# Rebalancing the input projection between phases, and turning 16 more expert blocks during the output projection

A Trainium2 kernel in raw Bass, reviewed for correctness before it was run.

## The reference

~~~python
import jax
import jax.numpy as jnp
from jax import lax
import numpy as np
D_MODEL = 2048
BATCH = 1
SEQ = 512
DEPTH = 1
SB_HEADS = 16
SB_HEAD_DIM = 64
SB_WIDTH = SB_HEADS * SB_HEAD_DIM
SB_BLOCK = 128
RWKV_HEADS = 16
RWKV_HEAD_DIM = 64
RWKV_WIDTH = RWKV_HEADS * RWKV_HEAD_DIM
DECAY_LORA = 64
ICLR_LORA = 64
GATE_LORA = 160
N_SHIFT_MIX = 6
GN_EPS = 64e-5
IN_COLS = 3 * SB_WIDTH + 4 * RWKV_WIDTH + 2 * D_MODEL
IN_SPLITS = (SB_WIDTH, 2 * SB_WIDTH, 3 * SB_WIDTH,
             3 * SB_WIDTH + RWKV_WIDTH, 3 * SB_WIDTH + 2 * RWKV_WIDTH,
             3 * SB_WIDTH + 3 * RWKV_WIDTH, 3 * SB_WIDTH + 4 * RWKV_WIDTH,
             3 * SB_WIDTH + 4 * RWKV_WIDTH + D_MODEL)
PEER_HEADS = 8
PEER_TOPK = 16
N_KEYS = 128
N_EXPERTS = N_KEYS * N_KEYS
PEER_KEY_DIM = 256
PEER_CHUNK = 128
PLE_DIM = 256
LN_EPS = 1e-5
DEEPNORM_ALPHA = (2 * DEPTH) ** 0.25
DEEPNORM_BETA = (8 * DEPTH) ** -0.25
kernel_name = 'hybrid_stickbreak_rwkv7_peer_block'
def _layer_norm(x, g, b):
    xf = x.astype(jnp.float32)
    mu = jnp.mean(xf, axis=-1, keepdims=True)
    var = jnp.mean(jnp.square(xf - mu), axis=-1, keepdims=True)
    return ((xf - mu) * lax.rsqrt(var + LN_EPS) * g + b).astype(x.dtype)
def _shift_lerp(z, mu):
    prev = jnp.pad(z, ((0, 0), (1, 0), (0, 0)))[:, :-1]
    return z + (prev - z) * mu
def _stick_breaking_attention(q, k, v):
    b, t, h, dh = q.shape
    n_blocks = t // SB_BLOCK
    scale = dh ** -0.5
    q_blocks = q.reshape(b, n_blocks, SB_BLOCK, h, dh).transpose(1, 0, 3, 2, 4)
    k_t = k.transpose(0, 2, 1, 3)
    v_t = v.transpose(0, 2, 1, 3)
    key_pos = jnp.arange(t)
    starts = jnp.arange(n_blocks) * SB_BLOCK
    def block(args):
        q_blk, start = args
        z = jnp.einsum('bhqd,bhkd->bhqk', q_blk, k_t).astype(jnp.float32) * scale
        q_pos = start + jnp.arange(SB_BLOCK)
        causal = key_pos[None, :] < q_pos[:, None]
        log_keep = jnp.where(causal, jax.nn.log_sigmoid(-z), 0.0)
        log_later = lax.cumsum(log_keep, axis=3, reverse=True) - log_keep
        w = jnp.where(causal, jnp.exp(jax.nn.log_sigmoid(z) + log_later), 0.0)
        return jnp.einsum('bhqk,bhkd->bhqd', w.astype(v_t.dtype), v_t)
    out = lax.map(block, (q_blocks, starts))
    return out.transpose(1, 0, 3, 2, 4).reshape(b, t, h * dh)
def _rwkv7_scan(r, log_w, k, v, a_vec, b_vec):
    bsz, _, h, n = r.shape
    def step(state, inp):
        r_t, lw_t, k_t, v_t, a_t, b_t = inp
        sa = jnp.einsum('bhvk,bhk->bhv', state, a_t)
        state = (state * jnp.exp(lw_t)[:, :, None, :]
                 + sa[..., None] * b_t[:, :, None, :]
                 + v_t[..., None] * k_t[:, :, None, :])
        return state, jnp.einsum('bhvk,bhk->bhv', state, r_t)
    xs = tuple(z.astype(jnp.float32).transpose(1, 0, 2, 3) for z in (r, log_w, k, v, a_vec, b_vec))
    _, y = lax.scan(step, jnp.zeros((bsz, h, n, n), jnp.float32), xs)
    return y.transpose(1, 0, 2, 3)
def _rwkv7_time_mix(r_in, k_in, v_in, c_in, mu, w0, w_lora1, w_lora2, a0, a_lora1, a_lora2,
                    g_lora1, g_lora2, k_k, k_a, r_k, lnx_w, lnx_b):
    bsz, t, _ = r_in.shape
    def heads(z):
        return z.reshape(bsz, t, RWKV_HEADS, RWKV_HEAD_DIM)
    r = _shift_lerp(r_in, mu[0])
    k = _shift_lerp(k_in, mu[1])
    v = _shift_lerp(v_in, mu[2])
    xw = _shift_lerp(c_in, mu[3])
    xa = _shift_lerp(c_in, mu[4])
    xg = _shift_lerp(c_in, mu[5])
    w = -jax.nn.softplus(-(w0 + jnp.tanh(xw @ w_lora1) @ w_lora2)) - 0.5
    log_decay = -jnp.exp(w.astype(jnp.float32))
    a = jax.nn.sigmoid(a0 + (xa @ a_lora1) @ a_lora2)
    g = jax.nn.sigmoid(xg @ g_lora1) @ g_lora2
    kk = heads(k * k_k).astype(jnp.float32)
    kk = kk / jnp.maximum(jnp.sqrt(jnp.sum(kk * kk, axis=-1, keepdims=True)), 1e-12)
    k = k * (1.0 + (a - 1.0) * k_a)
    rh, kh, vh, ah = heads(r), heads(k), heads(v), heads(a)
    y = _rwkv7_scan(rh, heads(log_decay), kh, vh, -kk, kk * ah)
    mean = jnp.mean(y, axis=-1, keepdims=True)
    var = jnp.mean(jnp.square(y - mean), axis=-1, keepdims=True)
    y = ((y - mean) * lax.rsqrt(var + GN_EPS)).reshape(bsz, t, RWKV_WIDTH) * lnx_w + lnx_b
    bonus = jnp.sum(rh * kh * r_k, axis=-1, keepdims=True) * vh
    y = y.astype(r_in.dtype) + bonus.reshape(bsz, t, RWKV_WIDTH)
    return y * g
def _peer_ffn(x, w_q, sub_keys, expert_u, expert_v):
    bsz, t, d = x.shape
    q = (x @ w_q).reshape(bsz, t, PEER_HEADS, 2, PEER_KEY_DIM // 2)
    s = jnp.einsum('bthcd,cnd->bthcn', q, sub_keys).astype(jnp.float32)
    top_s, top_i = lax.top_k(s, PEER_TOPK)
    cand_s = top_s[..., 0, :, None] + top_s[..., 1, None, :]
    cand_i = top_i[..., 0, :, None] * N_KEYS + top_i[..., 1, None, :]
    cand_s = cand_s.reshape(bsz, t, PEER_HEADS, PEER_TOPK * PEER_TOPK)
    cand_i = cand_i.reshape(bsz, t, PEER_HEADS, PEER_TOPK * PEER_TOPK)
    best_s, best_pos = lax.top_k(cand_s, PEER_TOPK)
    expert_idx = jnp.take_along_axis(cand_i, best_pos, axis=-1)
    gate = jax.nn.softmax(best_s, axis=-1)
    n_chunks = (bsz * t) // PEER_CHUNK
    n_sel = PEER_HEADS * PEER_TOPK
    xs = x.reshape(n_chunks, PEER_CHUNK, d)
    idx = expert_idx.reshape(n_chunks, PEER_CHUNK, n_sel)
    gs = gate.reshape(n_chunks, PEER_CHUNK, n_sel).astype(x.dtype)
    def chunk(args):
        xc, ic, gc = args
        u = jnp.take(expert_u, ic, axis=0)
        act = jax.nn.gelu(jnp.einsum('cd,cjd->cj', xc, u), approximate=False) * gc
        return jnp.einsum('cj,cjd->cd', act, jnp.take(expert_v, ic, axis=0))
    return lax.map(chunk, (xs, idx, gs)).reshape(bsz, t, d)
def setup_inputs(seed: int = 0) -> dict:
    key = jax.random.key(seed)
    ks = jax.random.split(key, 32)
    f32 = jnp.float32
    L = DEPTH
    def nrm(k, shape, scale):
        return jax.random.normal(k, shape, f32) * scale
    return {
        'x': nrm(ks[0], (BATCH, SEQ, D_MODEL), 1.0),
        'p': nrm(ks[1], (DEPTH, BATCH, SEQ, PLE_DIM), 1.0),
        'w_in': nrm(ks[2], (L, D_MODEL, IN_COLS), D_MODEL ** -0.5),
        'rwkv_mu': jax.random.uniform(ks[3], (L, N_SHIFT_MIX, RWKV_WIDTH), f32),
        'rwkv_w0': jax.random.uniform(ks[4], (L, RWKV_WIDTH), f32, -2.0, 1.0),
        'rwkv_w_lora1': nrm(ks[5], (L, RWKV_WIDTH, DECAY_LORA), RWKV_WIDTH ** -0.5),
        'rwkv_w_lora2': nrm(ks[6], (L, DECAY_LORA, RWKV_WIDTH), 0.1 * DECAY_LORA ** -0.5),
        'rwkv_a0': nrm(ks[7], (L, RWKV_WIDTH), 0.1),
        'rwkv_a_lora1': nrm(ks[8], (L, RWKV_WIDTH, ICLR_LORA), RWKV_WIDTH ** -0.5),
        'rwkv_a_lora2': nrm(ks[9], (L, ICLR_LORA, RWKV_WIDTH), 0.5 * ICLR_LORA ** -0.5),
        'rwkv_g_lora1': nrm(ks[10], (L, RWKV_WIDTH, GATE_LORA), RWKV_WIDTH ** -0.5),
        'rwkv_g_lora2': nrm(ks[11], (L, GATE_LORA, RWKV_WIDTH), GATE_LORA ** -0.5),
        'rwkv_k_k': 0.85 + nrm(ks[12], (L, RWKV_WIDTH), 0.05),
        'rwkv_k_a': 1.0 + nrm(ks[13], (L, RWKV_WIDTH), 0.05),
        'rwkv_r_k': nrm(ks[14], (L, RWKV_HEADS, RWKV_HEAD_DIM), 0.1),
        'rwkv_lnx_w': 1.0 + nrm(ks[15], (L, RWKV_WIDTH), 0.02),
        'rwkv_lnx_b': nrm(ks[16], (L, RWKV_WIDTH), 0.02),
        'w_up_a': nrm(ks[17], (L, SB_WIDTH, D_MODEL), SB_WIDTH ** -0.5),
        'w_up_b': nrm(ks[18], (L, RWKV_WIDTH, D_MODEL), RWKV_WIDTH ** -0.5),
        'w_o': nrm(ks[19], (L, D_MODEL, D_MODEL), DEEPNORM_BETA * D_MODEL ** -0.5),
        'ln1_w': 1.0 + nrm(ks[20], (L, D_MODEL), 0.02),
        'ln1_b': nrm(ks[21], (L, D_MODEL), 0.02),
        'peer_w_q': nrm(ks[22], (L, D_MODEL, PEER_HEADS * PEER_KEY_DIM), D_MODEL ** -0.5),
        'peer_sub_keys': nrm(ks[23], (L, 2, N_KEYS, PEER_KEY_DIM // 2), (PEER_KEY_DIM // 2) ** -0.5),
        'peer_u': nrm(ks[24], (L, N_EXPERTS, D_MODEL), D_MODEL ** -0.5),
        'peer_v': nrm(ks[25], (L, N_EXPERTS, D_MODEL), DEEPNORM_BETA),
        'ple_w_gate': nrm(ks[26], (L, D_MODEL, D_MODEL), D_MODEL ** -0.5),
        'ple_w_proj': nrm(ks[27], (L, PLE_DIM, D_MODEL), DEEPNORM_BETA * PLE_DIM ** -0.5),
        'ln2_w': 1.0 + nrm(ks[28], (L, D_MODEL), 0.02),
        'ln2_b': nrm(ks[29], (L, D_MODEL), 0.02),
    }
def reference(x, p, w_in, rwkv_mu, rwkv_w0, rwkv_w_lora1, rwkv_w_lora2, rwkv_a0, rwkv_a_lora1,
              rwkv_a_lora2, rwkv_g_lora1, rwkv_g_lora2, rwkv_k_k, rwkv_k_a, rwkv_r_k, rwkv_lnx_w,
              rwkv_lnx_b, w_up_a, w_up_b, w_o, ln1_w, ln1_b, peer_w_q, peer_sub_keys, peer_u, peer_v,
              ple_w_gate, ple_w_proj, ln2_w, ln2_b):
    bsz, t, _ = x.shape
    for i in range(DEPTH):
        proj = x @ w_in[i]
        sb_q, sb_k, sb_v, rw_r, rw_k, rw_v, rw_c, gate_a, gate_b = jnp.split(proj, IN_SPLITS, axis=-1)
        y_a = _stick_breaking_attention(
            sb_q.reshape(bsz, t, SB_HEADS, SB_HEAD_DIM),
            sb_k.reshape(bsz, t, SB_HEADS, SB_HEAD_DIM),
            sb_v.reshape(bsz, t, SB_HEADS, SB_HEAD_DIM)) @ w_up_a[i]
        y_b = _rwkv7_time_mix(
            rw_r, rw_k, rw_v, rw_c, rwkv_mu[i], rwkv_w0[i], rwkv_w_lora1[i], rwkv_w_lora2[i],
            rwkv_a0[i], rwkv_a_lora1[i], rwkv_a_lora2[i], rwkv_g_lora1[i], rwkv_g_lora2[i],
            rwkv_k_k[i], rwkv_k_a[i], rwkv_r_k[i], rwkv_lnx_w[i], rwkv_lnx_b[i]) @ w_up_b[i]
        mixed = (jax.nn.sigmoid(gate_a) * y_a + jax.nn.sigmoid(gate_b) * y_b) @ w_o[i]
        x = _layer_norm(DEEPNORM_ALPHA * x + mixed, ln1_w[i], ln1_b[i])
        ffn = _peer_ffn(x, peer_w_q[i], peer_sub_keys[i], peer_u[i], peer_v[i])
        ple = jax.nn.sigmoid(x @ ple_w_gate[i]) * (p[i] @ ple_w_proj[i])
        x = _layer_norm(DEEPNORM_ALPHA * x + ffn + ple, ln2_w[i], ln2_b[i])
    return x
_drawn_inputs = setup_inputs
def setup_inputs(seed=0):
    import zlib
    import numpy as np
    out = dict(_drawn_inputs(seed))
    spreads = {}
    factors = {'rwkv_w_lora1': 4.77,
     'rwkv_w_lora2': 4.732,
     'rwkv_k_k': 4.881,
     'rwkv_lnx_w': 3.706,
     'rwkv_lnx_b': 4.149,
     'ln2_w': 2.735,
     'ln2_b': 2.851}
    for name, (base, spread) in spreads.items():
        noise = np.random.default_rng([zlib.crc32(name.encode()), seed]).standard_normal(out[name].shape)
        drawn = base * np.exp(spread * noise) if base else spread * noise
        out[name] = jnp.asarray(drawn.astype(out[name].dtype))
    for name, factor in factors.items():
        out[name] = (out[name] * factor).astype(out[name].dtype)
    return out
~~~

## The kernel before

This version passed the check below.

Parts that the change does not touch are left out, as marked.

~~~python
import itertools
import math
from contextlib import ExitStack
import concourse.bass as bass
from concourse import mybir
P = 128
T = 512
D = 2048
KT = D // P
NB = T // P
IN_COLS = 11264
F32 = mybir.dt.float32
F32R = mybir.dt.float32r
U32 = mybir.dt.uint32
ALU = mybir.AluOpType
ACT = mybir.ActivationFunctionType
AX = mybir.AxisListType.X
def semaphores(nc, ctx, prefix):
    made = []
    def sem(name):
        made.append(nc.alloc_semaphore(prefix + name))
        return made[-1]
# ... lines 23 to 27 left out
class Steps:
    def __init__(self, eng_sem, first, names):
        self.sem, self.first, self.names = eng_sem, first, names.split()
    def at(self, turn, name):
        return turn * len(self.names) + (self.first + self.names.index(name) + 1)
    def end(self, turns):
        return self.first + turns * len(self.names)
class Turn:
    def __init__(self, eng, steps, turn):
        self.eng, self.steps, self.turn, self.n = eng, steps, turn, 0
    def mark(self, name, ins):
        assert self.steps.names[self.n] == name, (self.steps.names[self.n], name)
        self.n += 1
        return ins.then_inc(self.steps.sem, 1)
    def then(self, name, ins):
        self.mark(name, ins)
        self.eng.wait_ge(self.steps.sem, self.steps.at(self.turn, name))
class Setup:
    def __init__(self, pool, sem):
# ... lines 47 to 52 left out
        self.step(self.pool.memset(tile, value))
    def keep(self, tile, op, pattern, channel, fill, base=0):
        self.step(self.pool.affine_select(out=tile, in_=tile, compare_op=op, fill=fill, base=base,
                                          pattern=pattern, channel_multiplier=channel))
    def identity(self, ident):
        self.fill(ident[:, :], 0.0)
        self.keep(ident[:, :], ALU.not_equal, [[-1, P]], 1, 1.0)
def split(act, dve, part, whole, hi, lo, done):
    if part == "hi":
        return act.activation(hi, whole, ACT.Copy).then_inc(done, 1)
    return dve.tensor_tensor(lo, whole, hi.bitcast(F32), ALU.subtract).then_inc(done, 1)
def product(pe, out, lhs, rhs, first, last):
    for n, (a, b) in enumerate(((0, 0), (0, 1), (1, 0))):
        mm = pe.matmul(out, lhs[a], rhs[b], start=(first and n == 0), stop=(last and n == 2))
    return mm
LATE = 2 * KT
TURNED = IN_COLS // P - LATE
def turn_view(expert_u):
    return expert_u.rearrange("o (b g i) (a j) -> (o b) a i g j", g=4, i=32, a=4)
def turn(dve, out, raw, q):
    return dve.transpose(out.rearrange("p c (g i) -> p g c i", i=32),
                         raw[:, :, q * P:(q + 1) * P].rearrange("p g (c i) -> p g c i", i=32))
def project_in(nc, x, w_in, proj_t, expert_u, turned_d, xt):
    GW = 256
    NQ = TURNED
    Q = 4
    xv = x.rearrange("o (n p) d -> p (o n) d", p=P)
    wv = w_in.rearrange("o (k p) (g c) -> g p (o k) c", p=P, c=GW)
    ov = proj_t.rearrange("(g b p) t -> g p b t", b=2, p=P)
    with ExitStack() as ctx:
        sem = semaphores(nc, ctx, "a_")
        def sb(name, shape, dt=F32):
            return ctx.enter_context(nc.sbuf_tensor("a_" + name, shape, dt))
        ident = sb("ident", [P, P])
        xin = sb("xin", [P, NB, D])
        u_raw = [xin[:, r, :].rearrange("p (g f) -> p g f", g=4) for r in range(2)]
        u_turn = [xin[:, 2 + r, :].rearrange("p (c e) -> p c e", e=P) for r in range(2)]
        raw = [sb(f"raw{u}", [P, KT, GW]) for u in range(2)]
        w = [[sb(f"w{s}{r}", [P, KT, P], F32R) for r in range(4)] for s in range(2)]
        ob = [sb(f"ob{u}", [P, 2, T]) for u in range(2)]
        ps = ctx.enter_context(nc.psum_tensor("a_ps", [P, 8, T], F32))
# ... lines 94 to 99 left out
        stored = [sem(f"stored{u}") for u in range(2)]
        u_in, u_stored = [sem(f"u_in{r}") for r in range(2)], [sem(f"u_stored{r}") for r in range(2)]
        u_turned = sem("u_turned")
        block = ctx.enter_context(nc.Block())
        uv = turn_view(expert_u)
        def looped(eng, before, step):
            before()
            with eng.Fori(0, NQ // 4 - 1) as i:
                for s in range(4):
                    step(i * 4 + s, i, s, True)
            for s in range(4):
                step(NQ - 4 + s, NQ // 4 - 1, s, s < 2)
        @block.gpsimd
        def _(pool):
            Setup(pool, ident_done).identity(ident)
        @block.sync
        def _(sp):
# ... lines 117 to 121 left out
            def store(g, u, dst):
                for o in out_done:
                    sp.wait_ge(o, g + 3)
                sp.dma_start(dst, ob[u][:, :, :]).then_inc(stored[u], 16)
            def load_u(q, r):
                for z in range(4):
                    src = uv[q, z] if isinstance(q, int) else uv[bass.ds(q, 1), z].rearrange("b i g j -> (b i) g j")
                    sp.dma_start(u_raw[r][32 * z:32 * z + 32, :, :], src).then_inc(u_in[r], 16)
            def store_u(q, r):
                sp.wait_ge(u_turned, q * Q + Q)
                dst = turned_d[q] if isinstance(q, int) else \
                    turned_d[bass.ds(q, 1)].rearrange("q p c e -> (q p) c e")
                sp.dma_start(dst, u_turn[r]).then_inc(u_stored[r], 16)
            sp.wait_ge(x_turned, KT)
            for r in range(2):
                sp.sem_inc(u_stored[r], 16)
                load_u(r, r)
            with sp.Fori(0, NQ // 4 - 1) as i:
                for s in range(4):
                    if s % 2 == 0:
                        sp.wait_ge(lo_done, i * 4 + (s + 2))
                        sp.dma_start(raw[s // 2][:, :, :],
                                     wv[bass.ds(i * 2 + (2 + s // 2), 1)].rearrange("g p k c -> (g p) k c"))\
                          .then_inc(raw_in[s // 2], 16)
                    store_u(i * 4 + s, s % 2)
                    load_u(i * 4 + (s + 2), s % 2)
                    if s >= 2:
                        store(i * 2 + (s - 2), s - 2, ov[bass.ds(i * 2 + (s - 2), 1)].rearrange("g p b t -> (g p) b t"))
            for s in range(4):
                store_u(NQ - 4 + s, s % 2)
                if s < 2:
                    load_u(NQ - 2 + s, s % 2)
                else:
                    store(NQ // 2 - 4 + s, s - 2, ov[NQ // 2 - 4 + s])
            for u in range(2):
                sp.wait_ge(stored[u], 16 * (NQ // 4) + 16)
                sp.wait_ge(u_stored[u], 16 * (NQ // 2) + 16)
        @block.tensor
        def _(pe):
# ... lines 161 to 178 left out
        def halves(eng, part, copy, done):
# ... lines 180 to 198 left out
            def step(q, i, s, more):
# ... lines 200 to 205 left out
                if odd:
                    eng.wait_ge(u_in[s % 2], i * 128 + 64 * (s // 2 + 1))
                    eng.wait_ge(u_stored[s % 2], i * 32 + 16 * (s // 2 + 1))
                    for c in range(Q):
                        turn(eng, u_turn[s % 2][:, Q * c:Q * c + Q, :], u_raw[s % 2], c).then_inc(u_turned, 1)
            looped(eng, before, step)
        @block.scalar
# ... lines 213 to 217 left out
L = 64
NC = T // L
HD = 64
W = 1024
MB = W // P
H = W // HD
OFF_R = 3 * W
PARAMS = ["rwkv_w0", "rwkv_a0", "rwkv_k_k", "rwkv_k_a", "rwkv_r_k", "rwkv_lnx_w", "rwkv_lnx_b"]
DECAY = -math.exp(-0.5)
def rwkv_prepare(nc, proj_t, rwkv_mu, vecs, w_lora1, w_lora2, a_lora1, a_lora2, g_lora1, g_lora2,
# ... lines 228 to 230 left out
    with ExitStack() as ctx:
        def sb(name, shape, dt=F32):
            return ctx.enter_context(nc.sbuf_tensor("b_" + name, shape, dt))
# ... lines 234 to 266 left out
        ps = ctx.enter_context(nc.psum_tensor("b_ps", [P, 8, T], F32))
# ... lines 268 to 272 left out
        NV = 6 + len(PARAMS)
# ... lines 274 to 532 left out
def rwkv_scan(nc, ar_d, bk_t_d, g_d, v_d, decay_d, wt_d, y_d):
    with ExitStack() as ctx:
        def sb(name, shape, dt=F32):
            return ctx.enter_context(nc.sbuf_tensor("s_" + name, shape, dt))
# ... lines 537 to 547 left out
        ps = ctx.enter_context(nc.psum_tensor("s_ps", [P, 8, T], F32))
# ... lines 549 to 558 left out
        X, U, Y, S = (bank_pair(n) for n in range(4))
        @block.sync
        def _(sp):
            sp.dma_start(dec[:, :, :], decay_d).then_inc(dec_in, 16)
            def load(turn, u):
                def at(d):
                    return d[turn] if isinstance(turn, int) else \
                        d[bass.ds(turn, 1)].rearrange("o p a b -> (o p) a b")
                sp.dma_start(ar[u][:, :, :], at(ar_d)).then_inc(loaded[u], 16)
                sp.dma_start(g[u][:, :, :], at(g_d)).then_inc(loaded[u], 16)
                sp.dma_start(uv[u][L:P, :, :].rearrange("s (m e) j -> s m (e j)", e=2), at(v_d)).then_inc(loaded[u], 16)
                sp.dma_start(wt[u][:, :, :], at(wt_d)).then_inc(loaded[u], 16)
                sp.dma_start(bkt[u][:, :, :], at(bk_t_d)).then_inc(loaded[u], 16)
# ... lines 572 to 578 left out
        def _(pool):
            for u in range(2):
                pool.memset(uv[u][0:L, :, :], 0.0).then_inc(zeroed, 1)
            with pool.Fori(0, NC // 2 - 1) as i:
                for u in range(2):
                    pool.wait_ge(pe_.sem, pe_.at(i * 2 + u, "y1"))
                    pool.sem_inc(seq, 1)
                    pool.memset(uv[u][0:L, :, :], 0.0).then_inc(zeroed, 1)
        @block.tensor
        def _(pe):
            with pe.Fori(0, NC // 2) as i:
                for u in range(2):
# ... lines 591 to 613 left out
                    for half in range(2):
# ... lines 615 to 618 left out
                        for m in range(4 * half, 4 * half + 4):
                            mm = pe.matmul(S[:, m * P:(m + 1) * P], bkt[u][:, m, :],
                                           uv[u][:, 2 * m:2 * m + 2, :].rearrange("p e j -> p (e j)"),
                                           start=True, stop=True)
                        mm.then_inc(pe_.sem, 1)
                    pe.wait_ge(ac_.sem, n * 4 + 1)
                    for m in range(MB):
                        pe.matmul(Y[0:L, m * P:(m + 1) * P], ar[u][:, m, L:2 * L], state[:, m, :],
                                  start=True, stop=False, skip_group_check=True)
                        for e in range(2):
                            h = 2 * m + e
                            mm = pe.matmul(Y[0:L, h * HD:(h + 1) * HD], g[u][:, h, L:2 * L], uv[u][:, h, :],
                                           start=False, stop=True, skip_group_check=True)
                        if m % 4 == 3:
                            mm.then_inc(pe_.sem, 1)
        @block.scalar
        def _(act):
# ... lines 636 to 639 left out
            with act.Fori(0, NC // 2) as i:
                for u in range(2):
                    c = Turn(act, ac_, i * 2 + u)
                    act.wait_ge(pe_.sem, pe_.at(c.turn, "x1"))
                    c.mark("x1", act.copy(xs[:, 8:16, :].rearrange("p h j -> p (h j)"), X[0:L, hw:2 * hw]))
                    act.wait_ge(pe_.sem, pe_.at(c.turn, "u1"))
                    c.mark("u1", act.copy(uv[u][0:L, 8:16, :].rearrange("p h j -> p (h j)"), U[0:L, hw:2 * hw]))
                    act.wait_ge(y_out[u], i * 16 + 16)
                    for half in range(2):
                        act.wait_ge(pe_.sem, pe_.at(c.turn, f"y{half}"))
                        c.mark(f"y{half}", act.copy(ys[u][:, half * hw:(half + 1) * hw],
                                                    Y[0:L, half * hw:(half + 1) * hw]))
                    act.wait_ge(ac_.sem, ac_.at(c.turn, "y1"))
                    act.dma_start(y_d.rearrange("(c l) j -> c l j", l=L)[bass.ds(i * 2 + u, 1)]
                                  .rearrange("o l j -> (o l) j"), ys[u][:, :]).then_inc(y_out[u], 16)
# ... lines 655 to 657 left out
        def _(dve):
# ... lines 659 to 661 left out
            with dve.Fori(0, NC // 2) as i:
                for u in range(2):
# ... lines 664 to 667 left out
                    dve.wait_ge(pe_.sem, pe_.at(n, "u0"))
                    c.mark("u0", dve.tensor_copy(uv[u][0:L, 0:8, :].rearrange("p h j -> p (h j)"), U[0:L, 0:hw]))
                    dve.wait_ge(pe_.sem, pe_.at(n, "state1"))
                    for e in range(2):
# ... lines 672 to 676 left out
                    for e in range(2):
                        q, k = slice(64 * e, 64 * e + 64), slice(HD * e, HD * e + HD)
                        c.mark(f"decay{e}", dve.tensor_tensor(
                            state[q, :, k], hsum[q, :, :], dec[q, :, bass.ds(n, 1)].broadcast_to([64, MB, HD]),
                            ALU.mult))
NPAIR = MB
EXP_LN_SET = 6
def attention_and_inverse(nc, proj_t, at_d, g_d, wt_d, w_in, xt):
    pv = proj_t.rearrange("(b p) t -> b p t", p=P)
    width = [T - P * j for j in range(NB)]
    at0 = [sum(width[:j]) for j in range(NB)]
    TOTAL = sum(width)
    KQ, Q = 4, KT // 4
    PIECES = LATE * Q
    RR, WR = 2, 3
    AFTER = {"sums0": 3, "sums1": 3, "scores0": 5, "scores1": 5}
    PER_PAIR = sum(AFTER.values())
    assert PER_PAIR * NPAIR == PIECES
    with ExitStack() as ctx:
        def sb(name, shape, dt=F32):
            return ctx.enter_context(nc.sbuf_tensor("d_" + name, shape, dt))
        sem = semaphores(nc, ctx, "d_")
        ident = sb("ident", [P, P])
        tri = sb("tri", [P, P])
        neg = sb("neg", [P, P])
        qkv = [sb(f"qkv{b}", [P, 3, T]) for b in range(2)]
        qs = [sb(f"qs{b}", [P, T]) for b in range(2)]
        vt = [sb(f"vt{b}", [P, NB, P]) for b in range(2)]
        na = [sb(f"na{e}", [P, TOTAL]) for e in range(2)]
        sp_ = [sb(f"sp{e}", [P, NB, T]) for e in range(2)]
        w = [sb(f"w{e}", [P, NB, T]) for e in range(2)]
        oc = [sb(f"oc{b}", [P, T]) for b in range(2)]
        ps = ctx.enter_context(nc.psum_tensor("d_ps", [P, 8, T], F32))
# ... lines 710 to 727 left out
        FIRST_LATE = IN_COLS // P - LATE
# ... lines 729 to 733 left out
        BESIDE = PIECES * 5 // 6
        due = [WR + (BESIDE - WR) * sum(cost[:t + 1]) // sum(cost) for t in range(L)]
        @block.sync
        def _(sp):
# ... lines 738 to 747 left out
                sp.dma_start(raw[i % RR][:, :, :], wv[FIRST_LATE + i // Q, i % Q]).then_inc(raw_in[i % RR], 16)
            def store_late(n):
                sp.wait_ge(late_kept, n + 1)
                sp.dma_start(pv[FIRST_LATE + n], ob[:, :]).then_inc(late_stored, 16)
            load(0)
            for i in range(RR):
                load_piece(i)
            inverse.load(sp)
            load(1)
            for i in range(RR, PIECES):
                load_piece(i)
                p, n = divmod(i - RR, PER_PAIR)
                if n == 0 and p + 2 < NPAIR and p >= 0:
                    sp.wait_ge(z_done[1], p + 1)
                    load(p + 2)
                if n == 8 and p >= 1:
                    store(p - 1)
                if i % Q == 0 and i >= 2 * Q:
                    store_late(i // Q - 2)
                if i == BESIDE + RR + 1:
                    inverse.store(sp)
            store_late(LATE - 2)
            store(NPAIR - 2)
            store_late(LATE - 1)
            store(NPAIR - 1)
            for b in range(2):
                sp.wait_ge(out_stored[b], 16 * (NPAIR // 2))
            sp.wait_ge(late_stored, 16 * LATE)
            inverse.finish(sp)
        @block.gpsimd
        def _(pool):
# ... lines 779 to 809 left out
        def _(pe):
# ... lines 811 to 841 left out
            def pieces(first, count):
                for i in range(first, first + count):
                    n, q = divmod(i, Q)
                    pe.wait_ge(piece_lo, i + 1)
                    if q == 0 and n >= 2:
                        pe.wait_ge(late_kept, n - 1)
                    for k in range(KQ):
# ... lines 849 to 941 left out
GN_EPS = 64e-5
LN_EPS = 1e-5
ALPHA = 2 ** 0.25
GATE_A, GATE_B = 7 * MB, 7 * MB + KT
def rwkv_finish(nc, y_d, cols_d, bonus_d, gate_d, yb2):
    with ExitStack() as ctx:
        def sb(name, shape, dt=F32):
            return ctx.enter_context(nc.sbuf_tensor("e_" + name, shape, dt))
# ... lines 950 to 958 left out
        ps = ctx.enter_context(nc.psum_tensor("e_ps", [P, 8, T], F32))
# ... lines 960 to 1028 left out
def mix(nc, proj_t, at_d, yb2, w_up_a, w_up_b, mixed):
    GB, GW, G = 2, 256, D // 256
    UNITS = 2 * KT
    with ExitStack() as ctx:
        def sb(name, shape, dt=F32):
            return ctx.enter_context(nc.sbuf_tensor("m_" + name, shape, dt))
# ... lines 1035 to 1040 left out
        ps = ctx.enter_context(nc.psum_tensor("m_ps", [P, 8, T], F32))
# ... lines 1042 to 1097 left out
        def _(act):
# ... lines 1099 to 1107 left out
            for j in range(KT):
# ... lines 1109 to 1111 left out
                act.wait_ge(gated, 3 * j + 3)
                split(nc.scalar, nc.vector, "hi", gt[(j // GB) % 2][:, 0, j % GB, :], mixed[0][:, j, :],
                      mixed[1][:, j, :], mixed_hi)
                if j % GB == GB - 1 and j // GB + 1 < G:
                    open_gates(j // GB + 1)
        @block.vector
        def _(dve):
# ... lines 1119 to 1123 left out
            def lo_of(j):
                dve.wait_ge(mixed_hi, j + 1)
                split(nc.scalar, nc.vector, "lo", gt[(j // GB) % 2][:, 0, j % GB, :], mixed[0][:, j, :],
                      mixed[1][:, j, :], mixed_lo)
            for j in range(KT):
                for v in (2 * j + 2, 2 * j + 3):
# ... lines 1130 to 1143 left out
class Norm:
    def __init__(self, nc, ctx, prefix, sem, early=False):
        self.rings = NB if early else 2
        self.early = early
        self.stats = [ctx.enter_context(nc.sbuf_tensor(f"{prefix}_stats{u}", [P, 4, 6], F32)) for u in range(self.rings)]
        self.mv = [ctx.enter_context(nc.sbuf_tensor(f"{prefix}_mv{u}", [P, 3], F32)) for u in range(self.rings)]
# ... lines 1150 to 1174 left out
    def vector(self, dve, n, x, gain, shift):
        self.moments(dve, n, x)
        self.inverse(dve, n)
        self.scale(dve, n, x, gain, shift)
    def take_root(self, act, n):
        mv = self.mv[n % self.rings]
        act.wait_ge(self.measured.sem, self.measured.at(n, "eps"))
        act.activation(mv[:, 1:2], mv[:, 1:2], ACT.Sqrt).then_inc(self.root, 1)
    def centre(self, act, n, x):
        mv = self.mv[n % self.rings]
        act.wait_ge(self.inverted.sem, self.inverted.at(n, "less"))
        act.activation(x, x, ACT.Identity, bias=mv[:, 2:3], scale=mv[:, 1:2]).then_inc(self.centred, 1)
    def scalar(self, act, n, x):
        self.take_root(act, n)
        self.centre(act, n, x)
def out_project(nc, mixed, w_o, x, ln_w, ln_b, x1_d):
    GW, G = 512, D // 512
    KQ = 4
    PIECES = G * (KT // KQ)
    with ExitStack() as ctx:
        def sb(name, shape, dt=F32):
            return ctx.enter_context(nc.sbuf_tensor("o_" + name, shape, dt))
        sem = semaphores(nc, ctx, "o_")
        ident = sb("ident", [P, P])
        raw = [sb(f"raw{u}", [P, KQ, GW]) for u in range(3)]
        w = [[sb(f"w{p}{u}", [P, KQ, GW], F32R) for u in range(2)] for p in range(2)]
        res = sb("res", [P, NB, D])
        gain, shift = sb("gain", [P, D]), sb("shift", [P, D])
        norm = Norm(nc, ctx, "o", sem, early=True)
        ps = ctx.enter_context(nc.psum_tensor("o_ps", [P, 8, T], F32))
        const, x_in, ln_in, w_hi, w_lo = sem("const"), sem("x_in"), sem("ln_in"), sem("w_hi"), sem("w_lo")
        raw_in = [sem(f"raw_in{u}") for u in range(3)]
        made, added, turned, stored = sem("made"), sem("added"), sem("turned"), sem("stored")
        x2_hi, x2_lo = sem("x2_hi"), sem("x2_lo")
        block = ctx.enter_context(nc.Block())
        wv = w_o.rearrange("o (q k p) (g c) -> g q p (o k) c", p=P, c=GW, k=KQ)
        @block.gpsimd
        def _(pool):
            Setup(pool, const).identity(ident)
        @block.sync
        def _(sp):
            for q in range(PIECES):
                if q >= 3:
                    sp.wait_ge(w_lo, q - 2)
                sp.dma_start(raw[q % 3][:, :, :], wv[q // KQ, q % KQ]).then_inc(raw_in[q % 3], 16)
                if q == 2:
                    sp.dma_start(res[:, :, :], x.rearrange("o (n p) d -> p (o n) d", p=P)).then_inc(x_in, 16)
                if q == 6:
                    sp.dma_start(gain[:, :], ln_w.partition_broadcast(P)).then_inc(ln_in, 16)
                    sp.dma_start(shift[:, :], ln_b.partition_broadcast(P)).then_inc(ln_in, 16)
            for n in range(NB):
                sp.wait_ge(norm.steps.sem, norm.steps.at(n, "shift"))
                sp.dma_start(x1_d[n * P:(n + 1) * P, :], res[:, n, :]).then_inc(stored, 16)
            sp.wait_ge(stored, 16 * NB)
        @block.tensor
        def _(pe):
            for q in range(PIECES):
                g, kq = divmod(q, KQ)
                pe.wait_ge(w_lo, q + 1)
                for n in range(NB):
                    j = NB * g + n
                    if kq == 0 and j >= 8:
                        pe.wait_ge(added, j - 7)
                    for k in range(KQ):
                        d = KQ * kq + k
                        mm = product(pe, ps[:, j % 8, :], [z[:, d, n * P:(n + 1) * P] for z in mixed],
                                     [w[p][q % 2][:, k, :] for p in range(2)], d == 0, d == KT - 1)
                    mm.then_inc(made, 1)
            pe.wait_ge(const, 2)
            pe.wait_ge(added, G * NB)
# ... lines 1245 to 1262 left out
        def turned_of(n, k):
            return (ps[:, ((n * KT + k) // 4) % 8, :].rearrange("p (i t) -> p i t", t=P),
                    *(z[:, k:k + 4, n * P:(n + 1) * P] for z in mixed))
        @block.scalar
        def _(act):
            for q in range(PIECES):
                part_of(act, "hi", q)
            def keep(n):
# ... lines 1271 to 1281 left out
        def _(dve):
            part_of(dve, "lo", 0)
            part_of(dve, "lo", 1)
            dve.wait_ge(x_in, 16)
            def add(g):
                for n in range(NB):
                    j = NB * g + n
                    c = slice(GW * g, GW * (g + 1))
                    dve.wait_ge(made, NB * ((g + 1) * KQ - 1) + n + 1)
                    dve.scalar_tensor_tensor(res[:, n, c], res[:, n, c], ALPHA, ps[:, j % 8, :],
                                             ALU.mult, ALU.add).then_inc(added, 1)
                if g < G - 1:
                    dve.wait_ge(added, NB * (g + 1))
                    for n in range(NB):
                        norm.stats_of(dve, n, g, res[:, n, :])
            for q in range(2, PIECES):
                part_of(dve, "lo", q)
                if q % KQ == 1:
                    add(q // KQ - 1)
            add(G - 1)
            dve.wait_ge(added, G * NB)
            dve.wait_ge(ln_in, 32)
            def keep_rest(n):
                for k in range(0, KT, 4):
                    dve.wait_ge(x2_hi, (n * KT + k) // 4 + 1)
                    split(nc.scalar, nc.vector, "lo", *turned_of(n, k), x2_lo)
            for n in range(NB):
                norm.moments(dve, n, res[:, n, :])
            for n in range(NB):
                norm.inverse(dve, n)
            for n in range(NB):
                norm.scale(dve, n, res[:, n, :], gain[:, :], shift[:, :])
                if n >= 1:
                    keep_rest(n - 1)
            keep_rest(NB - 1)
PH = 8
TOPK = 16
NKEY = 128
LEAST = -3.0e38
SEL = PH * TOPK
PD = 256
FOLD = 4
FEW = P // FOLD
FETCH = P + FEW
DENSE = T - FETCH
JOBS = SEL + SEL // FOLD
KEPT = 3
def route(nc, x2, w_q, sub_keys, p_in, w_gate, w_proj, x1_d, found, gates, fetch_idx, fetch_gates, base_d, xs_d):
    GW = 256
    NJ = 2 * PH
    CW, CG, KQ, KP = 512, D // 512, 4, PD // P
    PIECE = KT // KQ + 1
    NR = CG * PIECE
    with ExitStack() as ctx:
        def sb(name, shape, dt=F32):
            return ctx.enter_context(nc.sbuf_tensor("f_" + name, shape, dt))
# ... lines 1338 to 1361 left out
        ps = ctx.enter_context(nc.psum_tensor("f_ps", [P, 8, T], F32))
# ... lines 1363 to 1438 left out
        def _(sp):
# ... lines 1440 to 1450 left out
            def load_x1(g):
                for n in range(NB):
                    if g >= 1:
                        sp.wait_ge(based, (g - 1) * NB + n + 1)
                    sp.dma_start(x1c[n][:, :], x1_d[n * P:(n + 1) * P, g * CW:(g + 1) * CW]).then_inc(x1c_in[n], 16)
            def store_base(g):
                for n in range(NB):
# ... lines 1458 to 1670 left out
def gate_matrix(nc, found, gates, gate_d, grid_last, last_stored, xs_d, xs):
    QUAD = 4
    NQ = P // QUAD
    SKIP = (FETCH - P) // QUAD
    UNITS = DENSE // QUAD
    RING = 4
    with ExitStack() as ctx:
        def sb(name, shape, dt=F32):
            return ctx.enter_context(nc.sbuf_tensor("g_" + name, shape, dt))
# ... lines 1680 to 1689 left out
        ps = ctx.enter_context(nc.psum_tensor("g_ps", [P, 8, T], F32))
# ... lines 1691 to 1704 left out
        def _(sp):
# ... lines 1706 to 1708 left out
            for n in range(NB - 2):
                sp.wait_ge(grid_kept, NQ * (n + 1) - SKIP)
                first = FETCH - P if n == 0 else 0
                t = P * (n + 1) - FETCH
# ... lines 1713 to 1783 left out
def experts(nc, x1_d, xs, gate_d, last_stored, fetch_idx, fetch_gates, expert_u, turned_d, expert_v, yt, yt_last, y_fetch):
    STEPS = NKEY
    GRP, Q = 4, 4
    GROUPS = STEPS // GRP
    CH, ADDED = KT, KT - KEPT
    HB = 2
    YB = 8 - HB - KEPT
    AR, RR, UR, VR, WR = 7, 4, 3, 2, 3
    SLOTS = (1, 2, 3, 5, 6, 7, 9, 10, 11, 13)
    with ExitStack() as ctx:
        def sb(name, shape, dt=F32, side="left"):
            return ctx.enter_context(nc.sbuf_tensor("h_" + name, shape, dt, side=side))
# ... lines 1796 to 1806 left out
        ps = ctx.enter_context(nc.psum_tensor("h_ps", [P, 8, T], F32))
# ... lines 1808 to 1846 left out
        def _(sp):
            def load_u(h):
                s = h // 2
                if h >= UR:
# ... lines 1851 to 1853 left out
                if is_raw(s):
                    for z in range(4):
                        sp.dma_start(u_raw[h % UR][32 * z:32 * z + 32, :].rearrange("p (g f) -> p g f", g=4),
                                     uv[b, z][:, :, half]).then_inc(u_in[h % UR], 16)
                else:
                    sp.dma_start(u_raw[h % UR][:, :].rearrange("p (c e) -> p c e", e=P),
                                 turned_d[b][:, h % 2 * KT // 2:(h % 2 + 1) * KT // 2, :]).then_inc(u_in[h % UR], 16)
            def load_gate(s):
                sp.dma_start(gt[s % 2][:, :], gate_d[block_of(s)]).then_inc(gt_in[s % 2], 16)
# ... lines 1863 to 1866 left out
            sp.wait_ge(last_stored, 16)
            sp.dma_start(x1[0][:, :], x1_d[0:P, :]).then_inc(x1_in, 16)
            for f in range(FOLD):
                sp.dma_start(x1[1][f * FEW:(f + 1) * FEW, :], x1_d[P:FETCH, :]).then_inc(x1_in, 16)
            load_gate(0)
            load_gate(1)
# ... lines 1873 to 1915 left out
        def _(act):
            def u_half(s, q):
                n, h = Q * s + q, 2 * s + q // 2
                if is_raw(s):
                    act.wait_ge(u_turned, Q * raw_before[s] + q + 1)
                else:
                    act.wait_ge(u_in[h % UR], in_before[h])
                if n >= WR:
                    act.wait_ge(h_used, n - WR + 1)
# ... lines 1925 to 1967 left out
        def _(dve):
            def turn_u(s, q):
                if not is_raw(s):
                    return
                h = 2 * s + q // 2
                dve.wait_ge(u_in[h % UR], in_before[h])
                if Q * s + q >= 2:
                    dve.wait_ge(u_lo, Q * s + q - 1)
                turn(dve, u_turn[q % 2][:, :, :], u_raw[h % UR][:, :].rearrange("p (g f) -> p g f", g=4), q % 2)\
                    .then_inc(u_turned, 1)
            def u_rest(s, q):
                n = Q * s + q
# ... lines 1980 to 2065 left out
def finish(nc, yt, yt_last, y_first, y_few, base_d, ln_w, ln_b, out_d):
    with ExitStack() as ctx:
        def sb(name, shape, dt=F32):
            return ctx.enter_context(nc.sbuf_tensor("r_" + name, shape, dt))
# ... lines 2070 to 2075 left out
        ps = ctx.enter_context(nc.psum_tensor("r_ps", [P, 8, T], F32))
# ... lines 2077 to 2088 left out
        def _(sp):
            for n in range(NB):
                sp.dma_start(base[n][:, :], base_d[n * P:(n + 1) * P, :]).then_inc(base_in[n], 16)
                if n == 0:
                    sp.dma_start(gain[:, :], ln_w.partition_broadcast(P)).then_inc(ln_in, 16)
                    sp.dma_start(shift[:, :], ln_b.partition_broadcast(P)).then_inc(ln_in, 16)
            for n in range(NB):
                sp.wait_ge(norm.steps.sem, norm.steps.at(n, "shift"))
# ... lines 2097 to 2140 left out
def build(nc, a, out):
    def dram(name, shape):
        return nc.dram_tensor(name, shape, F32, kind="Internal").ap()
    proj_t = dram("proj_t", [IN_COLS, T])
    ar_d, bk_t_d = dram("ar_d", [NC, P, MB, 2 * L]), dram("bk_t_d", [NC, P, MB, P])
    g_d, v_d = dram("g_d", [NC, P, H, 2 * L]), dram("v_d", [NC, L, MB, P])
    bonus_d, gate_d = dram("bonus_d", [MB, P, T]), dram("gate_d", [MB, P, T])
    cols_d, decay_d = dram("cols_d", [P, 6 + len(PARAMS), MB]), dram("decay_d", [P, MB, NC])
    wt_d, y_d, at_d = dram("wt_d", [NC, L, H, L]), dram("y_d", [T, W]), dram("at_d", [MB, P, T])
    x1_d, base_d = dram("x1_d", [T, D]), dram("base_d", [T, D])
    xs_d, sums_d = dram("xs_d", [2, P, KT, DENSE]), dram("sums_d", [NKEY, NKEY, DENSE])
    turned_d = dram("turned_d", [TURNED, P, KT, P])
    vecs = [a[n].rearrange("o (m e) j -> (o m) (e j)", e=2) if n == "rwkv_r_k" else
            a[n].rearrange("o (m p) -> (o m) p", p=P) for n in PARAMS]
    ctx_x = ExitStack()
    xt = [ctx_x.enter_context(nc.sbuf_tensor(f"xt_{p}", [P, KT, T], F32R)) for p in ("hi", "lo")]
    project_in(nc, a["x"], a["w_in"], proj_t, a["peer_u"], turned_d, xt)
    rwkv_prepare(nc, proj_t, a["rwkv_mu"], vecs, a["rwkv_w_lora1"], a["rwkv_w_lora2"], a["rwkv_a_lora1"],
                 a["rwkv_a_lora2"], a["rwkv_g_lora1"], a["rwkv_g_lora2"],
# ... lines 2160 to 2163 left out
    with ExitStack() as ctx:
        widths = (("first", SEL), ("few", SEL // FOLD))
        fetch_idx = [ctx.enter_context(nc.sbuf_tensor(f"idx_{n}", [P, c], U32)) for n, c in widths]
        fetch_gates = [ctx.enter_context(nc.sbuf_tensor(f"gates_{n}", [P, c], F32)) for n, c in widths]
        with ExitStack() as ctx_choice:
            found = [ctx_choice.enter_context(nc.sbuf_tensor(f"found{i}", [P, NB, SEL], F32)) for i in range(2)]
            gates = ctx_choice.enter_context(nc.sbuf_tensor("gates", [P, NB, SEL], F32))
            with ExitStack() as ctx_mixed:
                with ExitStack() as ctx_yb:
                    yb2 = [ctx_yb.enter_context(nc.sbuf_tensor(f"yb_{p}", [P, MB, T], F32R, side="right"))
                           for p in ("hi", "lo")]
                    rwkv_finish(nc, y_d, cols_d, bonus_d, gate_d, yb2)
                    mixed = [ctx_mixed.enter_context(nc.sbuf_tensor(f"mixed_{p}", [P, KT, T], F32R))
                             for p in ("hi", "lo")]
                    mix(nc, proj_t, at_d, yb2, a["w_up_a"], a["w_up_b"], mixed)
                out_project(nc, mixed, a["w_o"], a["x"], a["ln1_w"], a["ln1_b"], x1_d)
                route(nc, mixed, a["peer_w_q"], a["peer_sub_keys"], a["p"], a["ple_w_gate"], a["ple_w_proj"], x1_d,
                      found, gates, fetch_idx, fetch_gates, base_d, xs_d)
            sem = semaphores(nc, ctx, "x_")
            last_stored = sem("last_stored")
            xs = [ctx.enter_context(nc.sbuf_tensor(f"xs{p}", [P, KT, DENSE], F32R, side="right")) for p in range(2)]
            with nc.sbuf_tensor("grid_last", [P, NKEY, P], F32, side="right") as grid_last:
                gate_matrix(nc, found, gates, sums_d, grid_last, last_stored, xs_d, xs)
        yt = ctx.enter_context(nc.sbuf_tensor("yt", [P, KT - KEPT, DENSE], F32))
        yt_last = [ctx.enter_context(nc.sbuf_tensor(f"yt_last{i}", [P, DENSE], F32)) for i in range(KEPT)]
        y_fetch = [ctx.enter_context(nc.sbuf_tensor(f"y_{n}", [P, D], F32)) for n, _ in widths]
        experts(nc, x1_d, xs, sums_d, last_stored, fetch_idx, fetch_gates, a["peer_u"], turned_d, a["peer_v"], yt, yt_last, y_fetch)
        finish(nc, yt, yt_last, *y_fetch, base_d, a["ln2_w"], a["ln2_b"], out)
INPUTS = ["x", "p", "w_in", "rwkv_mu", "rwkv_w0", "rwkv_w_lora1", "rwkv_w_lora2", "rwkv_a0", "rwkv_a_lora1",
          "rwkv_a_lora2", "rwkv_g_lora1", "rwkv_g_lora2", "rwkv_k_k", "rwkv_k_a", "rwkv_r_k", "rwkv_lnx_w",
          "rwkv_lnx_b", "w_up_a", "w_up_b", "w_o", "ln1_w", "ln1_b", "peer_w_q", "peer_sub_keys", "peer_u",
          "peer_v", "ple_w_gate", "ple_w_proj", "ln2_w", "ln2_b"]
def kernel(**inputs):
# ... lines 2197 to 2201 left out
    for name in INPUTS:
        arrays[f"in_{name}"] = np.ascontiguousarray(inputs[name])
        a[name] = nc.dram_tensor(f"in_{name}", arrays[f"in_{name}"].shape, F32, kind="ExternalInput").ap()
    out = nc.dram_tensor("out", (1, T, D), F32, kind="ExternalOutput").ap()
# ... lines 2206 to 2208 left out
~~~

## The change

The change computes 72 of the 88 projected column blocks in `project_in` and leaves only the last 16, the second gate, to run beside attention. `project_in` therefore turns 72 blocks of the expert table instead of 56, and `out_project` turns 16 more, one per weight piece, through two raw buffers and one turned buffer. `experts` then finds 88 of its 128 blocks already turned in DRAM. The attention schedule gets half as many late pieces per pair, so its piece counts and store point are scaled to match.

~~~diff
--- before.py
+++ after.py
@@ -64,18 +64,19 @@
 def product(pe, out, lhs, rhs, first, last):
     for n, (a, b) in enumerate(((0, 0), (0, 1), (1, 0))):
         mm = pe.matmul(out, lhs[a], rhs[b], start=(first and n == 0), stop=(last and n == 2))
     return mm
-LATE = 2 * KT
-TURNED = IN_COLS // P - LATE
+LATE = KT
+EARLY = IN_COLS // P - LATE
+TURNED = EARLY + 16
 def turn_view(expert_u):
     return expert_u.rearrange("o (b g i) (a j) -> (o b) a i g j", g=4, i=32, a=4)
 def turn(dve, out, raw, q):
     return dve.transpose(out.rearrange("p c (g i) -> p g c i", i=32),
                          raw[:, :, q * P:(q + 1) * P].rearrange("p g (c i) -> p g c i", i=32))
 def project_in(nc, x, w_in, proj_t, expert_u, turned_d, xt):
     GW = 256
-    NQ = TURNED
+    NQ = EARLY
     Q = 4
     xv = x.rearrange("o (n p) d -> p (o n) d", p=P)
     wv = w_in.rearrange("o (k p) (g c) -> g p (o k) c", p=P, c=GW)
     ov = proj_t.rearrange("(g b p) t -> g p b t", b=2, p=P)
@@ -688,9 +689,9 @@
     TOTAL = sum(width)
     KQ, Q = 4, KT // 4
     PIECES = LATE * Q
     RR, WR = 2, 3
-    AFTER = {"sums0": 3, "sums1": 3, "scores0": 5, "scores1": 5}
+    AFTER = {"sums0": 2, "sums1": 2, "scores0": 2, "scores1": 2}
     PER_PAIR = sum(AFTER.values())
     assert PER_PAIR * NPAIR == PIECES
     with ExitStack() as ctx:
         def sb(name, shape, dt=F32):
@@ -759,9 +760,9 @@
                 p, n = divmod(i - RR, PER_PAIR)
                 if n == 0 and p + 2 < NPAIR and p >= 0:
                     sp.wait_ge(z_done[1], p + 1)
                     load(p + 2)
-                if n == 8 and p >= 1:
+                if n == 4 and p >= 1:
                     store(p - 1)
                 if i % Q == 0 and i >= 2 * Q:
                     store_late(i // Q - 2)
                 if i == BESIDE + RR + 1:
@@ -1186,9 +1187,9 @@
         act.activation(x, x, ACT.Identity, bias=mv[:, 2:3], scale=mv[:, 1:2]).then_inc(self.centred, 1)
     def scalar(self, act, n, x):
         self.take_root(act, n)
         self.centre(act, n, x)
-def out_project(nc, mixed, w_o, x, ln_w, ln_b, x1_d):
+def out_project(nc, mixed, w_o, x, ln_w, ln_b, x1_d, expert_u, turned_d):
     GW, G = 512, D // 512
     KQ = 4
     PIECES = G * (KT // KQ)
     with ExitStack() as ctx:
@@ -1199,21 +1200,33 @@
         raw = [sb(f"raw{u}", [P, KQ, GW]) for u in range(3)]
         w = [[sb(f"w{p}{u}", [P, KQ, GW], F32R) for u in range(2)] for p in range(2)]
         res = sb("res", [P, NB, D])
         gain, shift = sb("gain", [P, D]), sb("shift", [P, D])
+        u_raw = [sb(f"u_raw{r}", [P, 4, D // 4]) for r in range(2)]
+        u_turn = sb("u_turn", [P, KT, P])
         norm = Norm(nc, ctx, "o", sem, early=True)
         ps = ctx.enter_context(nc.psum_tensor("o_ps", [P, 8, T], F32))
         const, x_in, ln_in, w_hi, w_lo = sem("const"), sem("x_in"), sem("ln_in"), sem("w_hi"), sem("w_lo")
         raw_in = [sem(f"raw_in{u}") for u in range(3)]
         made, added, turned, stored = sem("made"), sem("added"), sem("turned"), sem("stored")
         x2_hi, x2_lo = sem("x2_hi"), sem("x2_lo")
+        u_in, u_turned, u_stored = [sem(f"u_in{r}") for r in range(2)], sem("u_turned"), sem("u_stored")
         block = ctx.enter_context(nc.Block())
+        uv = turn_view(expert_u)
         wv = w_o.rearrange("o (q k p) (g c) -> g q p (o k) c", p=P, c=GW, k=KQ)
         @block.gpsimd
         def _(pool):
             Setup(pool, const).identity(ident)
         @block.sync
         def _(sp):
+            def load_u(i):
+                if i >= 2:
+                    sp.wait_ge(u_turned, 4 * (i - 1))
+                for a in range(4):
+                    sp.dma_start(u_raw[i % 2][32 * a:32 * a + 32, :, :], uv[EARLY + i, a]).then_inc(u_in[i % 2], 16)
+            def store_u(i):
+                sp.wait_ge(u_turned, 4 * i + 4)
+                sp.dma_start(turned_d[EARLY + i], u_turn[:, :, :]).then_inc(u_stored, 16)
             for q in range(PIECES):
                 if q >= 3:
                     sp.wait_ge(w_lo, q - 2)
                 sp.dma_start(raw[q % 3][:, :, :], wv[q // KQ, q % KQ]).then_inc(raw_in[q % 3], 16)
@@ -1221,12 +1234,21 @@
                     sp.dma_start(res[:, :, :], x.rearrange("o (n p) d -> p (o n) d", p=P)).then_inc(x_in, 16)
                 if q == 6:
                     sp.dma_start(gain[:, :], ln_w.partition_broadcast(P)).then_inc(ln_in, 16)
                     sp.dma_start(shift[:, :], ln_b.partition_broadcast(P)).then_inc(ln_in, 16)
+                if q >= 3:
+                    store_u(q - 3)
+                if q >= 1:
+                    load_u(q - 1)
+            store_u(PIECES - 3)
+            load_u(PIECES - 1)
+            store_u(PIECES - 2)
+            store_u(PIECES - 1)
             for n in range(NB):
                 sp.wait_ge(norm.steps.sem, norm.steps.at(n, "shift"))
                 sp.dma_start(x1_d[n * P:(n + 1) * P, :], res[:, n, :]).then_inc(stored, 16)
             sp.wait_ge(stored, 16 * NB)
+            sp.wait_ge(u_stored, 16 * PIECES)
         @block.tensor
         def _(pe):
             for q in range(PIECES):
                 g, kq = divmod(q, KQ)
@@ -1293,12 +1315,21 @@
                 if g < G - 1:
                     dve.wait_ge(added, NB * (g + 1))
                     for n in range(NB):
                         norm.stats_of(dve, n, g, res[:, n, :])
+            def turn_u(i):
+                dve.wait_ge(u_in[i % 2], 64 * (i // 2 + 1))
+                if i >= 1:
+                    dve.wait_ge(u_stored, 16 * i)
+                for c in range(4):
+                    turn(dve, u_turn[:, 4 * c:4 * c + 4, :], u_raw[i % 2], c).then_inc(u_turned, 1)
             for q in range(2, PIECES):
                 part_of(dve, "lo", q)
                 if q % KQ == 1:
                     add(q // KQ - 1)
+                turn_u(q - 2)
+            turn_u(PIECES - 2)
+            turn_u(PIECES - 1)
             add(G - 1)
             dve.wait_ge(added, G * NB)
             dve.wait_ge(ln_in, 32)
             def keep_rest(n):
@@ -2175,9 +2206,10 @@
                     rwkv_finish(nc, y_d, cols_d, bonus_d, gate_d, yb2)
                     mixed = [ctx_mixed.enter_context(nc.sbuf_tensor(f"mixed_{p}", [P, KT, T], F32R))
                              for p in ("hi", "lo")]
                     mix(nc, proj_t, at_d, yb2, a["w_up_a"], a["w_up_b"], mixed)
-                out_project(nc, mixed, a["w_o"], a["x"], a["ln1_w"], a["ln1_b"], x1_d)
+                out_project(nc, mixed, a["w_o"], a["x"], a["ln1_w"], a["ln1_b"], x1_d, a["peer_u"],
+                            turned_d)
                 route(nc, mixed, a["peer_w_q"], a["peer_sub_keys"], a["p"], a["ple_w_gate"], a["ple_w_proj"], x1_d,
                       found, gates, fetch_idx, fetch_gates, base_d, xs_d)
             sem = semaphores(nc, ctx, "x_")
             last_stored = sem("last_stored")
~~~

## The check

The check is the build for the chip, then a run in the instruction-level simulator with its race detector on. The run must end, and the outputs must be finite and agree with the reference within bounds. The ways it can end:

A. it passes
B. a data race: two accesses to the same memory (SBUF, PSUM or DRAM) that nothing orders, a PSUM bank conflict among them
C. a semaphore race: a wait that different increments can meet, or an increment or clear that is not ordered with a wait and can change what the wait sees
D. deadlock or hang: instructions wait on each other for ever, whether the build finds the cycle, the simulator stops, or the run times out
E. NaN or inf turns up in an output or on the way
F. wrong values: finite, but they differ from the reference by more than the check allows
G. a read of memory that was never written or still holds another tile's data, or an access out of bounds
H. the build refuses the kernel: no space, an operand or instruction that the hardware rules do not allow, or a check of the builder such as low-precision accumulation
I. the chip stops the program with an error

## The review, before the run

**SBUF space in `out_project`.** The new tiles are `u_raw`, 2 × 8 KiB, and `u_turn`, 8 KiB.
- Live from outside: index and gate tables 1.25 KiB, `found` and `gates` 6 KiB, `mixed` 64 KiB.
- Local: `ident` 0.5, `raw` 24, `w` 32, `res` 32, gain and shift 16, new tiles 24, norm about 0.5 KiB.
- The total is about 200.3 KiB, below the roughly 208 KiB usable per partition. `project_in` already fits at 200.5 KiB, so this is safe.

**`u_raw` ring.** SP writes it and DVE reads it. `load_u(i)` waits `u_turned >= 4 * (i - 1)`, which is the end of turn i-2, the last reader of that slot. DVE waits `u_in[i % 2] >= 64 * (i // 2 + 1)`, four DMAs of 16. Only one batch per semaphore is in flight, so no partial counts can mix.

**`u_turn`, single buffer.** `store_u(i)` waits `4 * i + 4`. Turn i waits `u_stored >= 16 * i`, so store i-1 has landed. Only one store is in flight. SP ends on `u_stored >= 16 * PIECES`, which is 256 from 16 stores, so DRAM is complete before the later phases.

**Deadlock in `out_project`.**
- At SP trip q, `store_u(q - 3)` needs turn q-3. DVE runs that turn in iteration q-1, after `lo` of piece q-1, whose load was issued one SP trip earlier.
- Turn q-2 needs `load_u(q - 2)` from SP trip q-1 and `store_u(q - 3)` from trip q. SP issues both without needing turn q-2.
- `add(g)` in DVE iteration 4g+5 needs only PE pieces through 4g+3. PE at group 2 needs `add(0)`, done in iteration 5.
- Tail: `store_u(13)`, `load_u(15)`, `store_u(14)`, `store_u(15)` against turns 14 and 15 closes.
- `x_in` is issued at trip 2, before SP's first wait on a turn.

**Indices.** `EARLY + i` runs 72..87 and `turned_d` has 88 blocks, so every new block is written. `uv[EARLY + i, a]` is [32, 4, 512], matching the destination slice. `turn` gets the same shapes as in `project_in`.

**`project_in` with NQ = 72.** The loop makes 17 trips plus a tail. Weight groups reach 2·16+3 = 35, stores 0..33 then 34 and 35, and u loads reach 69 then 70 and 71. Final waits scale with NQ.

**Data needed early.** Attention and RWKV read blocks 0..55. Only gate B (72..87) is late, and `mix` reads it after attention.

**Attention.**
- PIECES = 64 and PER_PAIR = 8, so the assertion holds over 8 pairs.
- Late columns stored in the loop are 0..13, and the tail stores 14 and 15.
- BESIDE = 53, so `inverse.store` falls at i = 56, inside the loop, with the same offset as before.
- `store(p - 1)` now sits at i = 8p+6. An output placed after three of the four stages needs pieces through 8p+5, so it fits. The old point, 16p+10, was no looser for that placement.
- Column 2p+1 completes with piece 8p+7 and its buffer needs `store_late(2p)` at 8p+8, after `store(p - 1)`. That is harmless if the output of p-1 precedes the last stage, which the old schedule already required.
- The visible lines issue `store(6)` in the loop (i = 62, formerly 122) and again in the tail. The passing version did the same, though now with fewer pieces between them.

**Least trust.** The hidden consumers of `due` deserve the least. It now places 63 inverse steps in 50 piece positions, so several steps share a position. A scheduler taking at most one step per piece would never finish. The cost weighting suggests shared positions were already expected.

Next are the hidden `is_raw` and `block_of` in `experts`, with 88 turned blocks instead of 56. The visible code uses `raw_before` and `in_before`, which look table-driven.

**Numerics.** The same values arrive through the same transpose, and no arithmetic changes.

Chances: A 0.82, B 0.04, C 0.02, D 0.06, E 0.005, F 0.02, G 0.015, H 0.015, I 0.005.

Forecast: A.

## The result

The version failed with a data race.

~~~text
RaceCondition: Single-core race (core 0)
WRITE(at_d) without proper synchronization with prior op WRITE(at_d) that updates d_out_stored0 to 64, but this WRITE only waited on d_out_stored0 >= 48 since its last clear or decrement (200 increments before that are not counted). Both are SDMA packets (numbered per (queue, engine) ring, over the whole run, in the order their producers registered them): prior is packets on HWDGE queue of SP (qSPDynamicHW) engines 0,1,2,3,4,5,6,7,8,9,10,11,12,13,14,15 (#656 on engine 0); current is packets on HWDGE queue of SP (qSPDynamicHW) engines 0,1,2,3,4,5,6,7,8,9,10,11,12,13,14,15 (#659 on engine 0): sa [cut]
Prior Instruction I-2541 :  SP DMACopy wait:S[d_copied1]>=7 out=[dt.float32@at_d_set+393216:[[512, 128], [1, 512]]] in=[dt.float32@d_oc0_set:[[512, 128], [1, 512]]] queue=qSPDynamicHW mode=Copy oob_is_err=True cce_op=AluOpType.bypass single_packet=False ant_dge_precooked=True  update:S[d_out_stored0]+=16
Current Instruction I-2548 :  SP DMACopy wait:S[d_copied1]>=7 out=[dt.float32@at_d_set+393216:[[512, 128], [1, 512]]] in=[dt.float32@d_oc0_set:[[512, 128], [1, 512]]] queue=qSPDynamicHW mode=Copy oob_is_err=True cce_op=AluOpType.bypass single_packet=False ant_dge_precooked=True  update:S[d_out_stored0]+=16
~~~

## The repair

A later version passed the same check. Against the failing version:

~~~diff
--- before.py
+++ after.py
@@ -755,19 +755,19 @@
                 load_piece(i)
             inverse.load(sp)
             load(1)
             for i in range(RR, PIECES):
                 load_piece(i)
                 p, n = divmod(i - RR, PER_PAIR)
                 if n == 0 and p + 2 < NPAIR and p >= 0:
                     sp.wait_ge(z_done[1], p + 1)
                     load(p + 2)
-                if n == 4 and p >= 1:
+                if n == 4 and 1 <= p < NPAIR - 1:
                     store(p - 1)
                 if i % Q == 0 and i >= 2 * Q:
                     store_late(i // Q - 2)
                 if i == BESIDE + RR + 1:
                     inverse.store(sp)
             store_late(LATE - 2)
             store(NPAIR - 2)
             store_late(LATE - 1)
             store(NPAIR - 1)
~~~

## Why

**The fault.** Attention's SP program stores the output of pair 6 twice, and nothing orders the second store after the first. The first comes from `if n == 4 and p >= 1: store(p - 1)`. The second is the tail line `store(NPAIR - 2)`.

**Arithmetic.** After the change `PIECES` is 64, `PER_PAIR` is 8, `RR` is 2 and `NPAIR` is 8.
- `divmod(i - RR, PER_PAIR)` gives p = 7, n = 4 at i = 62, which is inside `range(RR, PIECES)`. The loop therefore issues `store(6)`.
- Trip 63 has p = 7, n = 5 and only loads piece 63. Neither trip 62 nor trip 63 is a multiple of `Q`, so no late store falls there.
- The tail then runs `store_late(14)` and `store(6)` again.

**How this gives the message.**
- Both instructions write `at_d_set+393216`. Since 393216 is 6 × 128 × 512, that is block 6. Both read `d_oc0_set`, and the wait printed on each is `d_copied1` at 7.
- Even pairs add to `d_out_stored0`. Pairs 0, 2 and 4 bring it to 48, and the first store of pair 6 brings it to 64. The second store is ordered only after 48, so the first may still be writing the same bytes.
- The packet numbers agree, if each DMA takes one number on the ring. #656 is the loop's `store(6)`, #657 is piece 63, #658 is `store_late(14)`, and #659 is the tail's `store(6)`.

The count is wrong as well. The two stores of block 6 bring `out_stored[0]` to 80 in all, while SP's final wait is `16 * (NPAIR // 2)`, or 64.

**What the change did.** The duplicate is older than the change. With `PIECES` = 128, `PER_PAIR` = 16 and `n == 8`, the old condition fired for p = 7 at i = 122, and the same tail followed. Between the two stores stood five piece loads (123 to 127), `store_late(29)` and `store_late(30)`. After the change there is one load and one late store. The halved schedule brought the two stores closer together.

**The repair.** `if n == 4 and 1 <= p < NPAIR - 1` stops the loop at p = 6, so it issues `store(0)` to `store(5)`. The tail issues 6 and 7. Each block is written once, and each `out_stored` semaphore gets four stores, exactly the 64 that SP waits for. This removes the cause; it does not hide it. A wait for `out_stored[0]` at 64 before the tail store would also have ordered the two writes, but it would have kept a useless transfer (not run).

The repair touches nothing else. The new turning work in `out_project`, `EARLY`, `TURNED` and the `AFTER` counts stay as they were, and that version passes, so none of them needed mending.

**Not settled.** The evidence does not show why the earlier version passed with the same duplicate. An ordering that comes through the additional piece loads and late store (part of `load_piece` is left out) could explain it. `load` is not called between the two stores, and `store` is the same in both versions.

## On a chip

Probably no wrong values: both stores write the same bytes from `d_oc0_set`, and no pair after 6 refills that buffer. The extra increments do let the wait for 64 be met by a mixture of the two transfers, as the Trainium skill's "DMA: Bandwidth & Descriptors" describes for DMAs that share a semaphore; but SP then waits for all of `late_stored`, whose last store is issued after both, and by that page each engine's increment lands only after its earlier writes. This rests on the code and that page, and no chip run is shown.

## The review in hindsight

The review found the cause and then let it go: "The visible lines issue `store(6)` in the loop (i = 62, formerly 122) and again in the tail. The passing version did the same, though now with fewer pieces between them." It noted the earlier pass, did not check whether anything ordered the pair of stores, gave B 0.04 and forecast A. Its own last clause named the thing that had changed.

Two visible checks were left undone. No printed line between the two stores waits for `out_stored[0]` at 64; what stands there is piece 63 and `store_late(14)`. And five stores of 16 bring the semaphore to 80, while `sp.wait_ge(out_stored[b], 16 * (NPAIR // 2))` expects 64. That mismatch suggests the duplicate was not meant.

Least trust went to `due` and to `is_raw`. The repaired version passes with both unchanged. The tracing of `out_project`'s rings and waits was consistent with that pass.

## What to carry to other kernels

When a loop with a lag is drained by a tail, list every index that each issues and check that they meet exactly once; then compare total increments with the final wait. That a duplicate passed before does not prove it ordered after a change: look for the wait between the two accesses, above all when the change shortens the stretch between them. Two DMA writes on the same queue are not ordered by the queue, so a second write to the same bytes needs something that shows the first one complete, such as a wait for its full count.
